# A change to a kernel

A Trainium2 kernel in raw Bass. Each change is traced through the code before it is run; then its result is given, and at the end why.

## The inputs

From the reference program:

~~~python
D_MODEL = 1024
BATCH = 1
SEQ = 1024
DEPTH = 1
HEAD_DIM = 64
A_GROUPS = ((128, 1), (512, 4), (2048, 16))
A_HEADS = 4
A_QKV_COLS = len(A_GROUPS) * 3 * A_HEADS * HEAD_DIM
A_OUT = A_HEADS * HEAD_DIM
B_Q_HEADS = 8
B_KV_HEADS = 2
B_GROUP = B_Q_HEADS // B_KV_HEADS
B_WINDOW = 128
B_Q_COLS = B_Q_HEADS * HEAD_DIM
B_KV_COLS = B_KV_HEADS * HEAD_DIM
M_HEADS = 4
M_HEAD_DIM = 128
M_Q_COLS = M_HEADS * M_HEAD_DIM
MEM_LEN = 256
IN_SPLITS = (A_QKV_COLS,
             A_QKV_COLS + B_Q_COLS,
             A_QKV_COLS + B_Q_COLS + B_KV_COLS,
             A_QKV_COLS + B_Q_COLS + 2 * B_KV_COLS)
IN_COLS = IN_SPLITS[-1] + M_Q_COLS
N_BRANCH = 3
D_FF = 2816
CONV_WIDTH = 3
ROPE_THETA = 500000.0
ROPE_DIM_FRAC = 4
BLOCK = 128
EPS = 1e-6
kernel_name = 'hybrid_dilated_swa_memory_convffn'
_drawn_inputs = setup_inputs
def setup_inputs(seed: int = 0) -> dict:
    key = jax.random.key(seed)
    ks = jax.random.split(key, 32)
    f32 = jnp.float32
    L = DEPTH
    def w(k, shape, fan_in):
        return jax.random.normal(k, shape, f32) * (fan_in ** -0.5)
    def gain(k, shape):
        return 1.0 + 0.02 * jax.random.normal(k, shape, f32)
    positions = (jax.random.randint(ks[2], (BATCH, 1), 0, 1024, dtype=jnp.int32)
                 + jnp.arange(SEQ, dtype=jnp.int32)[None, :])
    return {
        'x': jax.random.normal(ks[0], (BATCH, SEQ, D_MODEL), f32),
        'mem': jax.random.normal(ks[1], (BATCH, MEM_LEN, D_MODEL), f32),
        'positions': positions,
        'attn_norm': gain(ks[3], (L, D_MODEL)),
        'w_in': w(ks[4], (L, D_MODEL, IN_COLS), D_MODEL),
        'a_q_norm': gain(ks[5], (L, len(A_GROUPS), HEAD_DIM)),
        'a_k_norm': gain(ks[6], (L, len(A_GROUPS), HEAD_DIM)),
        'b_q_norm': gain(ks[7], (L, HEAD_DIM)),
        'b_k_norm': gain(ks[8], (L, HEAD_DIM)),
        'b_sinks': jax.random.normal(ks[9], (L, B_Q_HEADS), f32),
        'mem_norm': gain(ks[10], (L, D_MODEL)),
        'w_mem_kv': w(ks[11], (L, D_MODEL, 2 * M_Q_COLS), D_MODEL),
        'm_q_norm': gain(ks[12], (L, M_HEAD_DIM)),
        'm_k_norm': gain(ks[13], (L, M_HEAD_DIM)),
        'w_o_a': w(ks[14], (L, A_OUT, D_MODEL), A_OUT),
        'w_o_b': w(ks[15], (L, B_Q_COLS, D_MODEL), B_Q_COLS),
        'w_o_m': w(ks[16], (L, M_Q_COLS, D_MODEL), M_Q_COLS),
        'w_gate': w(ks[17], (L, D_MODEL, N_BRANCH * D_MODEL), D_MODEL),
        'b_gate': 0.01 * jax.random.normal(ks[18], (L, N_BRANCH * D_MODEL), f32),
        'w_out': w(ks[19], (L, D_MODEL, D_MODEL), D_MODEL),
        'ffn_norm': gain(ks[20], (L, D_MODEL)),
        'w_up': w(ks[21], (L, D_MODEL, 2 * D_FF), D_MODEL),
        'conv_w': w(ks[22], (L, CONV_WIDTH, 2 * D_FF), CONV_WIDTH),
        'conv_b': 0.01 * jax.random.normal(ks[23], (L, 2 * D_FF), f32),
        'w_down': w(ks[24], (L, D_FF, D_MODEL), D_FF),
    }
def setup_inputs(seed=0):
    import zlib
    import numpy as np
    out = dict(_drawn_inputs(seed))
    spreads = {}
    factors = {'attn_norm': 8.0,
     'a_q_norm': 8.0,
     'a_k_norm': 8.0,
     'b_q_norm': 8.0,
     'b_k_norm': 8.0,
     'b_sinks': 55.203,
     'mem_norm': 8.0,
     'm_q_norm': 8.0,
     'm_k_norm': 8.0,
     'b_gate': 33.767,
     'ffn_norm': 10.677,
     'conv_b': 20.917}
    for name, (base, spread) in spreads.items():
        noise = np.random.default_rng([zlib.crc32(name.encode()), seed]).standard_normal(out[name].shape)
        drawn = base * np.exp(spread * noise) if base else spread * noise
        out[name] = jnp.asarray(drawn.astype(out[name].dtype))
    for name, factor in factors.items():
        out[name] = (out[name] * factor).astype(out[name].dtype)
    return out
~~~

## The kernel

This version passes the check below. Parts that the changes do not touch are left out, as marked.

~~~python
import math
from collections import namedtuple
from contextlib import ExitStack
import concourse.bass as bass
import numpy as np
from concourse import mybir
F32 = mybir.dt.float32
F32R = mybir.dt.float32r
I32 = mybir.dt.int32
ALU = mybir.AluOpType
ACT = mybir.ActivationFunctionType
AX = mybir.AxisListType
# ... lines 13 to 18 left out
HALF = ROT // 2
# ... lines 20 to 91 left out
def layer(nc, x, mem, positions, attn_norm, w_in, a_q_norm, a_k_norm, b_q_norm, b_k_norm, b_sinks,
          mem_norm, w_mem_kv, m_q_norm, m_k_norm, w_o_a, w_o_b, w_o_m, w_gate, b_gate, w_out,
          ffn_norm, w_up, conv_w, conv_b, w_down, out):
    S, D = x.shape[1], x.shape[2]
    NT, NK = S // P, D // P
# ... lines 97 to 102 left out
    with ExitStack() as whole:
# ... lines 104 to 125 left out
        x1, spare = attn_out[:, 0:NT, :], attn_out[:, NT:NT + 2, :]
# ... lines 127 to 131 left out
        with ExitStack() as middle:
            taps = sb("taps", [P, 4, 2 * FF // P], ctx=middle)
            bias = sb("gate_bias", [P, 3 * NK], ctx=middle)
            x1_stats = sb("x1_stats", [P, NK + 2 * NT], ctx=middle)
            f_in = [sem(f"f_in{b}") for b in range(4)]
            out_done, x1_done, m_lo, h_lo, h_last, taps_ready = (
                sem(n) for n in ("out_done", "x1_done", "m_lo", "h_lo", "h_last", "taps_ready"))
# ... lines 139 to 153 left out
            ffn_area = sb("ffn_area", [P, NK, S], ctx=middle)
# ... lines 155 to 157 left out
            ffn = feed_forward(nc, sem, w_up, w_down, out_t, ps, act_hi, act_lo, attn_out, attn_lo, staging, taps, ffn_area,
                               late_slot, f_hi, f_lo, t_all, f_in, out_done, x1_done, m_lo, h_lo, h_last, taps_ready)
            gates_and_outputs(nc, x_t, w_gate, b_gate, w_o_a, w_o_b, w_o_m, w_out, ffn_norm, conv_w, conv_b, w_up, ps,
                              act_hi, act_lo, ident, half_power, attn_out, attn_hi, attn_lo, first_gate, first_gate_in,
                              g_raw, g_hi, g_lo, gate, bias, gates_dram, o_raw, o_hi, o_lo, merged, wo_raw, wo,
                              x1, x1_stats, spare, ffn_area, taps, f_in, out_done, x1_done, m_lo, h_lo, h_last, taps_ready, ffn)
# ... lines 164 to 174 left out
def input_projections(nc, x_t, mem_t, positions, attn_norm, w_in, a_q_norm, a_k_norm, b_q_norm, b_k_norm,
                      b_sinks, mem_norm, w_mem_kv, m_q_norm, m_k_norm, w_gate, w_raw, first_gate, first_gate_in, stats_dram, factor_dram, ps, act_hi, act_lo,
                      ident, ident_ready, half_power, attn_out, gathered_odd):
    NK, S = act_hi.shape[1], act_hi.shape[2]
    NX = 10
    inv_d = 1.0 / (NK * P)
    with ExitStack() as ctx:
# ... lines 182 to 266 left out
        def x_split(eng, n):
            eng.wait_ge(x_lo_even, (n + 1) // 2)
            eng.wait_ge(x_lo_odd, n // 2)
# ... lines 270 to 274 left out
        def x_low(eng, n):
            eng.wait_ge(x_hi, n + 1)
            hi, lo, c = (mem_hi, mem_lo, n) if n < 2 else (act_hi, act_lo, n - 2)
            eng.tensor_tensor(lo[:, :, c * P:(c + 1) * P], x_slot[n].rearrange("p (k n) -> p k n", n=P),
                              hi[:, :, c * P:(c + 1) * P].bitcast(F32), ALU.subtract
                              ).then_inc(x_lo_odd if n % 2 else x_lo_even, 1)
        def w_split(eng, n):
            on_pool, on_dve = low_count(n)
            eng.wait_ge(w_lo_pool, on_pool)
            if on_dve:
                eng.wait_ge(w_lo_dve, on_dve)
        def w_low(eng, n):
            na, nb = STAGES[n // 8][4:6]
            eng.wait_ge(w_hi_done, n + 1)
            eng.tensor_tensor(w_lo[:, n % 8, 0:na + nb], raw(n)[:, 0:na + nb],
                              w_hi[:, n % 8, 0:na + nb].bitcast(F32), ALU.subtract
# ... lines 291 to 298 left out
        def gather_from(eng, j):
            if not strided(j - 1):
                eng.wait_ge(x_hi, NX)
                x_split(eng, NX)
            eng.wait_ge(proj_done, j - 1)
        def v_wait(eng, j):
            before = units_before(j - RK + 2)
            if before:
                eng.wait_ge(pv_done, before)
# ... lines 308 to 397 left out
        def _(pool):
# ... lines 399 to 414 left out
            def x_rms(n):
                pool.wait_ge(x_sq, n + 1)
                link(pool.tensor_scalar(row_rstd[:, n:n + 1], row_sums[:, n:n + 1], inv_d, EPS, ALU.mult, ALU.add))
# ... lines 418 to 422 left out
            def norm_and_rope(j):
# ... lines 424 to 430 left out
                link(pool.tensor_scalar(head_rstd[:, i % 2, 0:nh], head_ss[:, i % 2, 0:nh], 1.0 / dh, EPS,
                                        ALU.mult, ALU.add))
# ... lines 433 to 457 left out
                pool.tensor_tensor(buf[:, :, 0:ROT], rope_a[:, 0:nh, :], rope_b[:, 0:nh, :],
                                   ALU.add).then_inc(roped, 1)
# ... lines 460 to 609 left out
        def _(dve):
# ... lines 611 to 625 left out
            def angles():
# ... lines 627 to 629 left out
                link(dve.tensor_reduce(parity[:, 1:2], prob[:, 1, 1, 0:64], AX.X, ALU.add))
                link(dve.tensor_scalar(parity[:, 0:1], parity[:, 1:2], -1.0, MASKED, ALU.mult, ALU.add))
# ... lines 632 to 645 left out
            def reduce_angles():
# ... lines 647 to 651 left out
                link(dve.tensor_scalar(turns[:, 0, :], angle[:, 0, :], 1.0 / two_pi, 0.25, ALU.mult, ALU.add))
                link(dve.tensor_scalar(turns[:, 0, :], turns[:, 0, :], magic, None, ALU.add))
                link(dve.tensor_scalar(turns[:, 1, :], angle[:, 1, :], 1.0 / two_pi, magic, ALU.mult, ALU.add))
                link(dve.tensor_scalar(turns[:, :, :], turns[:, :, :], -magic, None, ALU.add))
                for part in (part1, part2, part3):
                    link(dve.scalar_tensor_tensor(out=angle[:, :, :], in0=turns[:, :, :], scalar=-part, in1=angle[:, :, :],
                                                  op0=ALU.mult, op1=ALU.add))
                link(dve.tensor_scalar(angle[:, 0, :], angle[:, 0, :], math.pi / 2, None, ALU.add))
# ... lines 660 to 671 left out
            def sum_squares(j):
# ... lines 673 to 680 left out
                dve.tensor_reduce(head_ss[:, i % 2, 0:nh], square[:, 0:nh * dh].rearrange("p (h d) -> p h d", d=dh),
                                  AX.X, ALU.add).then_inc(ss_done, 1)
# ... lines 683 to 726 left out
            def minima(n):
# ... lines 728 to 739 left out
                for e in range(2):
                    low, _ = unit_stats(n, e)
                    start = START_MIN if kind == "A" else neg_sink[:, u + 4 * e:u + 4 * e + 1]
                    ins = dve.tensor_tensor_reduce(prob[:, n % RP, e, c0:256].rearrange("p (b n) -> p b n", n=P),
                                                   scores[:, e, c0:256].rearrange("p (b n) -> p b n", n=P), mask, 1.0, start,
                                                   ALU.add, ALU.min, low)
# ... lines 746 to 748 left out
                if kind == "B":
                    dve.wait_ge(min_done, n + 1)
                    dve.tensor_tensor(small[:, n % RP, 4:6], small[:, n % RP, 0:2], neg_sink[:, u:u + 5:4],
                                      ALU.subtract).then_inc(sink_gap, 1)
            def divide(n):
# ... lines 754 to 759 left out
                if kind == "B":
                    dve.wait_ge(sink_exp, count_b(n) + 1)
                    link(dve.tensor_tensor(small[:, n % RP, 6:8], total, small[:, n % RP, 4:6], ALU.add))
# ... lines 763 to 783 left out
            def merge_factors():
# ... lines 785 to 794 left out
                for g in range(3):
                    ins = dve.tensor_tensor(e[:, g], mx, lows[g], ALU.subtract)
# ... lines 797 to 802 left out
                link(dve.tensor_tensor(total, f[:, 0], f[:, 1], ALU.add))
                link(dve.tensor_tensor(total, total, f[:, 2], ALU.add))
# ... lines 805 to 810 left out
            def merge_use(m):
# ... lines 812 to 828 left out
                dve.tensor_tensor(dst, dst, src, ALU.add).then_inc(group_added, 1)
# ... lines 830 to 1047 left out
def gates_and_outputs(nc, x_t, w_gate, b_gate, w_o_a, w_o_b, w_o_m, w_out, ffn_norm, conv_w, conv_b, w_up, ps,
                      act_hi, act_lo, ident, half_power, attn_out, attn_hi, attn_lo, first_gate, first_gate_in,
                      g_raw, g_hi, g_lo, gate, bias, gates_dram, o_raw, o_hi, o_lo, merged, wo_raw, wo,
                      x1, x1_stats, spare, staged, taps, f_in, out_done, x1_done, m_lo, h_lo, h_last, taps_ready, ffn):
    NT, NK, D = x1.shape[1], act_hi.shape[1], x1.shape[2]
    NG, UN, NS = BR * NK, 2 * BR, 2 * NK
# ... lines 1054 to 1057 left out
    HALF = [slice(0, 512), slice(512, 1024)]
    with ExitStack() as ctx:
        def sem(name):
            return ctx.enter_context(nc.semaphore(name))
        gain, sums, rstd = x1_stats[:, 0:NK], x1_stats[:, NK:NK + NT], x1_stats[:, NK + NT:NK + 2 * NT]
# ... lines 1063 to 1071 left out
        res_in = [sem(f"res_in{t}") for t in range(NT // 2)]
# ... lines 1073 to 1076 left out
        SUMS = [(t, 0) for t in range(4)] + [(t, 1) for t in range(4)] + [(t, h) for t in range(4, NT) for h in range(2)]
# ... lines 1078 to 1081 left out
        def wait_g_low(eng, n):
            if n == 0:
                eng.wait_ge(g_lo_first, 1)
            else:
                eng.wait_ge(g_lo_done, n)
        def wo_free(eng, n):
            eng.wait_ge(out_summed, UN * (NK - 1) + (2 if n < 2 else 4 if n < 6 else UN))
            if n >= 10:
                eng.wait_ge(added, 4 * NK)
            if WO_SLOT[n] == 0:
                eng.wait_ge(m_lo, NK)
        block = ctx.enter_context(nc.Block())
        @block.sync
        def _(sp):
# ... lines 1096 to 1144 left out
            for n in range(NS):
# ... lines 1146 to 1148 left out
                if 6 <= n < 6 + NT:
# ... lines 1150 to 1159 left out
            for t in range(NT):
# ... lines 1161 to 1164 left out
        def _(act):
# ... lines 1166 to 1221 left out
            for t in range(NT):
# ... lines 1223 to 1232 left out
            act.wait_ge(x1_turned, NT)
            act.activation(taps[:].rearrange("p j n -> p (j n)"), ps[:, 0, 0:4 * TAPS], ACT.Copy).then_inc(taps_ready, 1)
            high(NT - 1)
            ffn.scalar(act)
        @block.gpsimd
        def _(pool):
            def low_o_weights(f, b):
                i0, tiles = O_TILES[b]
                pool.wait_ge(o_hi_done, BR * f + b + 1)
                pool.tensor_tensor(o_lo[:, i0:i0 + tiles, :], o_raw[:, i0:i0 + tiles, :],
                                   o_hi[:, i0:i0 + tiles, :].bitcast(F32), ALU.subtract).then_inc(o_lo_done, 1)
            def low_merged(f):
                pool.wait_ge(m_hi, f + 1)
                pool.tensor_tensor(act_lo[:, f, :], merged[:, f, :], act_hi[:, f, :].bitcast(F32), ALU.subtract).then_inc(m_lo, 1)
            def low_w_out(n):
                pool.wait_ge(wo_hi_done, n + 1)
                pool.tensor_tensor(wo[:, WO_SLOT[n], 1, :], wo_raw[:, n % NRAW_O, :],
                                   wo[:, WO_SLOT[n], 0, :].bitcast(F32), ALU.subtract).then_inc(wo_lo_done, 1)
            for n in range(1, NG):
                pool.wait_ge(g_hi_done, n + 1)
                pool.tensor_tensor(g_lo[:, n % 3], g_raw[:, n % 2], g_hi[:, n % 3].bitcast(F32), ALU.subtract).then_inc(g_lo_done, 1)
# ... lines 1254 to 1266 left out
            def low(t):
                pool.wait_ge(h_hi, t + 1)
                pool.tensor_tensor(act_lo[:, :, t * P:(t + 1) * P], staged[:, t % 2, :].rearrange("p (k n) -> p k n", n=P),
                                   act_hi[:, :, t * P:(t + 1) * P].bitcast(F32), ALU.subtract).then_inc(h_lo, 1)
            for t in range(NT):
                pool.wait_ge(x1_sq, t + 1)
                pool.tensor_scalar(rstd[:, t:t + 1], sums[:, t:t + 1], 1.0 / D, EPS, ALU.mult, ALU.add).then_inc(x1_rs, 1)
# ... lines 1274 to 1281 left out
        def _(dve):
            dve.wait_ge(g_hi_done, 1)
            dve.tensor_tensor(g_lo[:, 0], first_gate, g_hi[:, 0].bitcast(F32), ALU.subtract).then_inc(g_lo_first, 1)
            for i in range(AT):
                dve.wait_ge(attn_hi_done, i + 1)
                dve.tensor_tensor(attn_lo[:, i, :], attn_out[:, i, :], attn_hi[:, i, :].bitcast(F32), ALU.subtract
                                  ).then_inc(attn_lo_done, 1)
            def weigh(f, b, half):
                at = UN * f + 2 * b + half
                if half == 0:
                    dve.wait_ge(gate_in[b], 16 * (f + 1))
                dve.wait_ge(out_summed, at + 1)
                dst = merged[:, f, HALF[half]] if b == 0 else gate[:, b, HALF[half]]
                dve.tensor_tensor(dst, ps[:, 4 + at % 4, :], gate[:, b, HALF[half]], ALU.mult).then_inc(weighed, 1)
            def add(f, b, half):
# ... lines 1297 to 1300 left out
                dve.tensor_tensor(dst, dst, gate[:, b, HALF[half]], ALU.add).then_inc(added, 1)
            for f in range(NK):
                for b in range(BR):
                    for half in range(2):
                        weigh(f, b, half)
                        if b >= 1 and half == 1:
                            add(f, b, 0)
                            add(f, b, 1)
            def gained(t):
                dve.wait_ge(x1_turned, t + 1 + (t == NT - 1))
# ... lines 1311 to 1314 left out
            for n, (t, half) in enumerate(SUMS):
                if half == 0:
                    dve.wait_ge(res_in[t // 2], 32)
                dve.wait_ge(out_done, n + 1)
                dst = x1[:, t, half * 512:(half + 1) * 512]
                dve.tensor_tensor(dst, ps[:, n % 4, :], dst, ALU.add).then_inc(x1_done, 1)
# ... lines 1321 to 1326 left out
            gained(NT - 1)
            t = NT - 1
            dve.wait_ge(h_hi, t + 1)
            dve.tensor_tensor(act_lo[:, :, t * P:(t + 1) * P], staged[:, t % 2, :].rearrange("p (k n) -> p k n", n=P),
                              act_hi[:, :, t * P:(t + 1) * P].bitcast(F32), ALU.subtract).then_inc(h_last, 1)
            ffn.vector(dve)
        @block.tensor
        def _(pe):
# ... lines 1335 to 1346 left out
            for f in range(NK):
                for b in range(BR):
# ... lines 1349 to 1351 left out
                    for half in range(2):
                        at = UN * f + 2 * b + half
                        if at >= 4:
                            pe.wait_ge(weighed, at - 3)
                        for i in range(tiles):
                            for m, (w, a) in enumerate(((o_hi, attn_hi), (o_hi, attn_lo), (o_lo, attn_hi))):
                                ins = pe.matmul(ps[:, 4 + at % 4, :], w[:, i0 + i, :], a[:, t0 + i, HALF[half]],
# ... lines 1359 to 1367 left out
            def share(n, k):
# ... lines 1369 to 1373 left out
                if k == NK - 1:
                    ins.then_inc(out_done, 1)
# ... lines 1376 to 1381 left out
            for n in range(4, 2 * NT):
# ... lines 1383 to 1393 left out
            pe.wait_ge(x1_done, 2 * NT - 3)
# ... lines 1395 to 1398 left out
            turn(NT - 1)
            ffn.tensor(pe)
FeedForward = namedtuple("FeedForward", "store_x1 first_high first_low sync scalar gpsimd vector tensor_first tensor")
def feed_forward(nc, sem, w_up, w_down, out_t, ps, act_hi, act_lo, attn_out, attn_lo, staging, taps, ffn_area, late_slot,
                 f_hi, f_lo, t_all, f_in, out_done, x1_done, m_lo, h_lo, h_last, taps_ready):
    NK, S, NT = act_hi.shape[1], act_hi.shape[2], 8
    FT = w_down.shape[1] // P
    H = S // 2
    HALF = [slice(0, H), slice(H, S)]
    z_dram = nc.dram_tensor("z", (FT, P, S), F32, kind="Internal").ap()
    x1_dram = nc.dram_tensor("x1_kept", (NT, P, S), F32, kind="Internal").ap()
    w_hi_done, w_lo_done, s_added, p_done = (sem(n) for n in ("fw_hi_done", "fw_lo_done", "s_added", "p_done"))
# ... lines 1411 to 1417 left out
    sums_raw = ffn_area[:, 6:8, :].rearrange("p a (b n) -> p (a b) n", b=2)
    z_raw = sums_raw
    s1, u2, u3 = (staging[:, i * H:(i + 1) * H] for i in range(3))
    conv = attn_out[:, NT:NT + 2, :]
# ... lines 1422 to 1427 left out
    PLAIN = 2
    GROUPS = [[(0, 0), (1, 0), (0, 1), (1, 1)], [(0, 0), (0, 1), (1, 0), (1, 1)]]
    GROUP_BANK = [[1, 2, 3, 0], [4, 5, 6, 7]]
    A11, A12, A22, S1, S2, S3, S4 = range(7)
    P1, P6, P5, P2, P7, P4, P3 = range(7)
    def done(p, i):
        return 4 * p + i + 1 if p < PLAIN else 4 * PLAIN + 7 * (p - PLAIN) + i + 1
    CAST_ORDER = {0: ("tile0", "tile1"), 1: ("A1", "A22", "A21"), 2: ("S2", "S34", "A1", "S1", "A22")}
    LATER = ("S12", "A1", "A22", "S34")
    def cast_count(p, part):
        if p < 3:
            return sum(len(CAST_ORDER[m]) for m in range(p)) + CAST_ORDER[p].index(part) + 1
        return sum(len(CAST_ORDER[m]) for m in range(3)) + 4 * (p - 3) + LATER.index(part) + 1
    def raw_tile(p, e):
        return ffn_area[:, 2 + 2 * (p % 2) + e, :]
    def wait_raw(eng, p, e):
        eng.wait_ge(f_in[2 * (p % 2) + e], 16 * (p // 2 + 1))
    def copied_count(p):
        return 4 * PLAIN + p - PLAIN + 1
    U2, C11, U3, U4, C22, C21, C12 = range(1, 8)
    LAST_READ = {P6: U2, P5: C22, P2: C11, P7: U3, P4: C21, P3: C12}
    def summed_count(p, which):
        return 7 * (p - PLAIN) + which
    def bank_of(p, i):
        return (7 * (p - PLAIN) + i) % 8
    def bank(p, i):
        return ps[:, bank_of(p, i), :]
    def bank_read(eng, p, i):
        if i == P1:
            eng.wait_ge(copied, copied_count(p))
        else:
            eng.wait_ge(summed, summed_count(p, LAST_READ[i]))
    PARTS = {"tile0": (0, 0, S), "tile1": (1, 0, S), "A1": (0, 0, S), "A21": (1, 0, H), "A22": (1, H, S)}
    PLACE = {"A1": (A11, A12), "A22": (A22, A22), "A21": (S1, S1), "S1": (S1, S1), "S2": (S2, S2), "S12": (S1, S2),
             "S34": (S3, S4)}
    def part_source(p, part):
        if part in PARTS:
            e, lo, hi = PARTS[part]
            return raw_tile(p, e)[:, lo:hi]
        a, b = PLACE[part]
        return sums_raw[:, a - S1:b - S1 + 1, :].rearrange("p a n -> p (a n)")
    def part_place(p, part, parts, first):
        if p == 0:
            return first[:, PARTS[part][0], :]
        a, b = PLACE[part]
        return parts[:, a:b + 1, :].rearrange("p a n -> p (a n)")
    def wd_slot(k):
        if k < 3:
            return attn_lo[:, 2 * k, :], attn_lo[:, 2 * k + 1, :]
        if k < 9:
            j, m = (k - 3) // 2, (k - 3) % 2
            return tuple(t_all[:, j, w, 2 * m:2 * m + 2, :].rearrange("p a n -> p (a n)") for w in range(2))
        if k < 17:
            return act_hi[:, k - 9, :], act_lo[:, k - 9, :]
        if k < 20:
            i = 2 * (k - 17)
            return tuple(f[:, i:i + 2, :].rearrange("p a n -> p (a n)") for f in (f_hi, f_lo))
        if k == 20:
            return late_slot[:, 0, :], late_slot[:, 1, :]
        return attn_lo[:, 8, :], attn_lo[:, 9, :]
    def wd_free(eng, k):
        if k < 3:
            eng.wait_ge(t_lo_done, 8)
        elif k < 9:
            eng.wait_ge(p_done, done(FT - 1, P7))
        elif k < 20:
            eng.wait_ge(p_done, done(FT - 1, P3))
        elif k == 20:
            eng.wait_ge(tapped, 4 * FT)
        else:
            eng.wait_ge(z_out, 16 * FT)
    def wd_raw(k):
        return ffn_area[:, 2 + k % 4, :]
    WD_LOADS = [6, 6, 5, 5]
    def z_place_free(eng, m):
        if m >= 2:
            h, k = (m - 2) // FT, (m - 2) % FT
            if k < FT - 2:
                eng.wait_ge(k_done, (FT - 2) * h + k + 1)
            else:
                eng.wait_ge(y_done, 8 * (h + 1))
    def kept(t):
        return ffn_area[:, 2 + t, :]
    BANK = [(bank_of(FT - 1, 0) - 1 + i) % 8 for i in range(8)]
    def store_x1(sp, t):
        sp.dma_start(x1_dram[t], attn_out[:, t, :]).then_inc(x1_out, 16)
    def sync(sp):
        def load_up(p):
            last = {0: "tile1", 1: "A21"}
            sp.wait_ge(w_lo_done, cast_count(p - 2, last.get(p - 2, "A22")))
            for e in range(2):
                load_w_up(sp, w_up, ffn_area, p, e, f_in)
        def store_z(p):
            sp.wait_ge(z_done, p + 1)
            sp.dma_start(z_dram[p], conv[:, 0, :]).then_inc(z_out, 16)
        def load_wd(k):
            if k < 4:
                sp.wait_ge(w_lo_done, cast_count(FT - 2 + k // 2, "A22"))
            else:
                sp.wait_ge(wd_lo_done, k - 3)
            sp.dma_start(wd_raw(k), w_down[0, k * P:(k + 1) * P, :]).then_inc(f_in[k % 4], 16)
        def load_z(m):
            h, k = m // FT, m % FT
            sp.wait_ge(z_out, 16 * (k + 1))
            if m < 4:
                sp.wait_ge(w_lo_done, cast_count(FT - 1, "S34"))
            else:
                sp.wait_ge(z_lo_done, m - 3)
            sp.dma_start(z_raw[:, m % 4, :], z_dram[k, :, HALF[h]]).then_inc(z_in[m % 4], 16)
        def load_kept(h, t):
            if h == 0:
                sp.wait_ge(wd_lo_done, 4 * (WD_LOADS[t] - 1) + t + 1)
            else:
                sp.wait_ge(stored, 16 * 8)
            sp.dma_start(kept(t), x1_dram[4 * h + t]).then_inc(f_in[t], 16)
        def store_out(h, i):
            t, half = i // 2, i % 2
            sp.wait_ge(y_added, 8 * h + i + 1)
            sp.dma_start(out_t[4 * h + t][:, HALF[half]], kept(t)[:, HALF[half]]).then_inc(stored, 16)
        load_up(2)
        load_up(3)
        store_z(0)
        sp.wait_ge(x1_out, 16 * NT)
        for p in range(4, FT):
            load_up(p)
            store_z(p - 3)
        store_z(FT - 3)
        for k in range(2):
            load_wd(k)
        for m in range(2):
            load_z(m)
        for k in range(2, 4):
            load_wd(k)
        store_z(FT - 2)
        for m in range(2, 4):
            load_z(m)
        store_z(FT - 1)
        for k in range(4, FT):
            load_wd(k)
            load_z(k)
        for t in (2, 3, 0, 1):
            load_kept(0, t)
        for m in range(FT, FT + 4):
            load_z(m)
        for i in range(8):
            store_out(0, i)
        for m in range(FT + 4, 2 * FT):
            load_z(m)
            if m == FT + 8:
                for t in range(4):
                    load_kept(1, t)
        for i in range(8):
            store_out(1, i)
        sp.wait_ge(stored, 16 * 16)
    def high(act, p, part):
        act.activation(part_place(p, part, f_hi, first_hi), part_source(p, part), ACT.Copy).then_inc(w_hi_done, 1)
    def first_high(act, e):
        wait_raw(act, 0, e)
        high(act, 0, ("tile0", "tile1")[e])
    def scalar(act):
        def copy_group(p, g):
            e, half = GROUPS[p][g]
            act.wait_ge(p_done, done(p, g))
            if p == 0:
                if e == 0:
                    act.wait_ge(h_lo, NT - 1)
                else:
                    act.wait_ge(h_last, 1)
            else:
                act.wait_ge(tapped, 4 * (p - 1) + (2 if e else 4))
            act.activation(u[:, e, HALF[half]], ps[:, GROUP_BANK[p][g], :], ACT.Copy).then_inc(copied, 1)
        def t_high(j, r):
            act.wait_ge(t_made, 10 * r + (4, 8, 6, 10)[j])
            if j == 2:
                act.wait_ge(p_done, done(0, 3))
            if j == 3:
                act.wait_ge(p_done, done(1, 3))
                dst, src = act_hi[:, 2 * r:2 * r + 2, HALF[1]], t4_raw[:, r]
            else:
                dst, src = t_all[:, j, 0, 2 * r:2 * r + 2, :], (t1_raw, t2_raw, t3_raw)[j]
            act.activation(dst, src, ACT.Copy).then_inc(t_hi_done, 1)
        def cast(p, part):
            if part in PARTS:
                wait_raw(act, p, PARTS[part][0])
            else:
                act.wait_ge(s_added, 4 * (p - PLAIN) + (1 if part == "S1" else 3 if part in ("S2", "S12") else 4))
            if p == 1:
                act.wait_ge(out_done, 2 * NT)
            elif p == 2:
                if part in ("A1", "S1", "A22"):
                    act.wait_ge(p_done, done(1, 1 if part == "A1" else 3))
            else:
                act.wait_ge(p_done, done(p - 1, {"S12": P5, "A1": P2, "A22": P4, "S34": P3}[part]))
            high(act, p, part)
        def first_copy(p):
            act.wait_ge(p_done, done(p, P1))
            if p > PLAIN:
                act.wait_ge(summed, summed_count(p - 1, C11))
            act.activation(s1, bank(p, P1), ACT.Copy).then_inc(copied, 1)
        def own_tap(p, e):
            feature = p + e * FT
            if p < PLAIN:
                act.wait_ge(copied, 4 * p + 4)
            elif e == 1:
                act.wait_ge(summed, summed_count(p, C21))
            else:
                act.wait_ge(summed, summed_count(p, C12))
            if p >= 1:
                if e == 1:
                    act.wait_ge(z_done, p)
                else:
                    act.wait_ge(z_out, 16 * p)
            act.activation(conv[:, e, :], u[:, e, :], ACT.Identity, scale=taps[:, 2, feature:feature + 1],
                           bias=taps[:, 3, feature:feature + 1]).then_inc(tap2_done, 1)
        def silu(p):
            act.wait_ge(tapped, 4 * p + 4)
            act.activation(conv[:, 0, :], conv[:, 0, :], ACT.Silu).then_inc(silu_done, 1)
        def z_high(m):
            act.wait_ge(z_in[m % 4], 16 * (m // 4 + 1))
            z_place_free(act, m)
            if m < 2:
                act.wait_ge(t_lo_done, 8)
            act.activation(z_hi[:, m % 2, :], z_raw[:, m % 4, :], ACT.Copy).then_inc(z_hi_done, 1)
        def wd_high(k):
            act.wait_ge(f_in[k % 4], 16 * (FT // 2 + k // 4 + 1))
            wd_free(act, k)
            act.activation(wd_slot(k)[0], wd_raw(k), ACT.Copy).then_inc(wd_hi_done, 1)
        act.wait_ge(taps_ready, 1)
        copy_group(0, 0)
        for part in CAST_ORDER[1]:
            cast(1, part)
        copy_group(0, 1)
        t_high(0, 0)
        copy_group(0, 2)
        t_high(1, 0)
        copy_group(0, 3)
        t_high(2, 0)
        cast(2, "S2")
        cast(2, "S34")
        own_tap(0, 1)
        own_tap(0, 0)
        t_high(0, 1)
        t_high(2, 1)
        t_high(1, 1)
        cast(2, "A1")
        silu(0)
        for g in range(4):
            copy_group(1, g)
        cast(2, "S1")
        cast(2, "A22")
        for r in range(2):
            t_high(3, r)
        for p in range(PLAIN, FT):
            if p >= 3:
                cast(p, "S34")
# ... lines 1683 to 1691 stand in the diff
        for k in range(2):
            wd_high(k)
        z_high(0)
        wd_high(2)
        z_high(1)
        own_tap(FT - 1, 1)
        own_tap(FT - 1, 0)
        silu(FT - 1)
        for k in range(3, FT):
            wd_high(k)
            z_high(k - 1)
        for m in range(FT - 1, 2 * FT):
            z_high(m)
    def low(pool, p, part):
        pool.wait_ge(w_hi_done, cast_count(p, part))
        pool.tensor_tensor(part_place(p, part, f_lo, first_lo), part_source(p, part),
# ... lines 1708 to 1713 stand in the diff
            pool.wait_ge(t_hi_done, n)
            if j == 3:
                dst, hi, src = (a[:, 2 * r:2 * r + 2, HALF[1]] for a in (act_lo, act_hi)), None, t4_raw[:, r]
                dst, hi = dst
            else:
# ... lines 1719 to 1739 stand in the diff
                               ).then_inc(z_lo_done, 1)
# ... lines 1741 to 1747 stand in the diff
        low(pool, 2, "S34")
        t_low(0, 1)
        t_low(2, 1)
        t_low(1, 1)
        for part in ("A1", "S1", "A22"):
            low(pool, 2, part)
        t_low(3, 0)
        t_low(3, 1)
        for p in range(PLAIN, FT):
# ... lines 1757 to 1763 stand in the diff
            z_low(m)
    def vector(dve):
        def combine(r):
            a, b = slice(2 * r, 2 * r + 2), slice(4 + 2 * r, 6 + 2 * r)
            hi, lo = act_hi[:].bitcast(F32), act_lo[:].bitcast(F32)
            at = 10 * r
            def step(n, out, x, y, op):
                ins = dve.tensor_tensor(out, x, y, op)
                ins.then_inc(t_made, 1)
            if r == 1:
                dve.wait_ge(t_lo_done, 1)
            step(1, t1_raw, hi[:, a, HALF[1]], hi[:, a, HALF[0]], ALU.subtract)
            step(2, low_raw, lo[:, a, HALF[1]], lo[:, a, HALF[0]], ALU.subtract)
            if r == 1:
                dve.wait_ge(t_lo_done, 3)
            step(3, t3_raw, hi[:, b, HALF[1]], hi[:, a, HALF[1]], ALU.subtract)
            dve.wait_ge(t_made, at + 2)
            step(4, t1_raw, t1_raw, low_raw, ALU.add)
            step(5, t2_raw, lo[:, b, HALF[1]], lo[:, a, HALF[1]], ALU.subtract)
            dve.wait_ge(t_made, at + 5)
            step(6, t3_raw, t3_raw, t2_raw, ALU.add)
            dve.wait_ge(t_made, at + 6)
            step(7, t2_raw, t3_raw, hi[:, a, HALF[0]], ALU.add)
            dve.wait_ge(t_made, at + 7)
            step(8, t2_raw, t2_raw, lo[:, a, HALF[0]], ALU.add)
            dve.wait_ge(t_made, at + 8)
            step(9, t4_raw[:, r], t2_raw, hi[:, b, HALF[0]], ALU.subtract)
            dve.wait_ge(t_made, at + 9)
            step(10, t4_raw[:, r], t4_raw[:, r], lo[:, b, HALF[0]], ALU.subtract)
        def other_taps(p, e):
            dst, src, feature = conv[:, e, :], u[:, e, :], p + e * FT
            at = 4 * p + (0 if e else 2)
            dve.wait_ge(tap2_done, 2 * p + (1 if e else 2))
            dve.scalar_tensor_tensor(out=dst[:, 1:S], in0=src[:, 0:S - 1], scalar=taps[:, 1, feature:feature + 1],
                                     in1=dst[:, 1:S], op0=ALU.mult, op1=ALU.add).then_inc(tapped, 1)
            dve.wait_ge(tapped, at + 1)
            dve.scalar_tensor_tensor(out=dst[:, 2:S], in0=src[:, 0:S - 2], scalar=taps[:, 0, feature:feature + 1],
                                     in1=dst[:, 2:S], op0=ALU.mult, op1=ALU.add).then_inc(tapped, 1)
        def product(p):
            dve.wait_ge(silu_done, p + 1)
            dve.wait_ge(tapped, 4 * p + 2)
            dve.tensor_tensor(conv[:, 0, :], conv[:, 0, :], conv[:, 1, :], ALU.mult).then_inc(z_done, 1)
        def u2_sum(p):
            dve.wait_ge(copied, copied_count(p))
            dve.wait_ge(p_done, done(p, P6))
            dve.tensor_tensor(u2, bank(p, P6), s1, ALU.add).then_inc(summed, 1)
        def c11_sum(p):
            dve.wait_ge(p_done, done(p, P2))
            dve.tensor_tensor(u[:, 0, HALF[0]], bank(p, P2), s1, ALU.add).then_inc(summed, 1)
        def u3_u4_sums(p):
            dve.wait_ge(p_done, done(p, P7))
            dve.wait_ge(summed, summed_count(p, U2))
            dve.tensor_tensor(u3, bank(p, P7), u2, ALU.add).then_inc(summed, 1)
            dve.wait_ge(summed, summed_count(p, U3))
            dve.tensor_tensor(u2, bank(p, P5), u2, ALU.add).then_inc(summed, 1)
        def c22_sum(p):
            dve.tensor_tensor(u[:, 1, HALF[1]], bank(p, P5), u3, ALU.add).then_inc(summed, 1)
        def c21_sum(p):
            dve.wait_ge(p_done, done(p, P4))
            dve.tensor_tensor(u[:, 1, HALF[0]], u3, bank(p, P4), ALU.subtract).then_inc(summed, 1)
        def c12_sum(p):
            dve.wait_ge(p_done, done(p, P3))
            dve.wait_ge(summed, summed_count(p, U4))
            dve.tensor_tensor(u[:, 0, HALF[1]], bank(p, P3), u2, ALU.add).then_inc(summed, 1)
        def wd_low(k):
            hi, lo = wd_slot(k)
            dve.wait_ge(wd_hi_done, k + 1)
            dve.tensor_tensor(lo, wd_raw(k), hi.bitcast(F32), ALU.subtract).then_inc(wd_lo_done, 1)
        def add(h, i):
            t, half = i // 2, i % 2
            if half == 0:
                dve.wait_ge(f_in[t], 16 * (FT // 2 + WD_LOADS[t] + h + 1))
            dve.wait_ge(y_done, 8 * h + i + 1)
            dst = kept(t)[:, HALF[half]]
            dve.tensor_tensor(dst, ps[:, BANK[i], :], dst, ALU.add).then_inc(y_added, 1)
        dve.wait_ge(taps_ready, 1)
        dve.wait_ge(h_lo, NT - 1)
        dve.wait_ge(h_last, 1)
        dve.wait_ge(x1_out, 16 * NT)
        for r in range(2):
            combine(r)
        for e in (1, 0):
            other_taps(0, e)
        product(0)
        for p in range(PLAIN, FT):
            if p > PLAIN:
                c12_sum(p - 1)
            other_taps(p - 1, 1)
# ... lines 1852 to 1857 stand in the diff
            c21_sum(p)
        for k in range(3):
            wd_low(k)
        c12_sum(FT - 1)
        for e in (1, 0):
            other_taps(FT - 1, e)
        product(FT - 1)
        for k in range(3, FT):
            wd_low(k)
        for h in range(2):
            for i in range(8):
                add(h, i)
    def block_product(pe, out, w_at, acts, start=True, stop=True):
        for k in range(4):
            a_hi, a_lo = acts(k)
            w_hi, w_lo = w_at(k)
            for i, (w, a) in enumerate(((w_hi, a_hi), (w_hi, a_lo), (w_lo, a_hi))):
                ins = pe.matmul(out, w, a, start=(start and k == 0 and i == 0), stop=(stop and k == 3 and i == 2))
        return ins
    def act_at(depth, half):
        return lambda k: (act_hi[:, 4 * depth + k, HALF[half]], act_lo[:, 4 * depth + k, HALF[half]])
    def t_at(j):
        if j == 3:
            return act_at(0, 1)
        return lambda k: (t_all[:, j, 0, k, :], t_all[:, j, 1, k, :])
    def slot_at(slot):
        return lambda k: (f_hi[:, slot, k * P:(k + 1) * P], f_lo[:, slot, k * P:(k + 1) * P])
    def first_at(e, depth):
        cols = [slice((4 * depth + k) * P, (4 * depth + k + 1) * P) for k in range(4)]
        return lambda k: (first_hi[:, e, cols[k]], first_lo[:, e, cols[k]])
    def group(pe, p, g):
        e, half = GROUPS[p][g]
        if p == 0:
            pe.wait_ge(w_lo_done, cast_count(0, ("tile0", "tile1")[e]))
        else:
            pe.wait_ge(w_lo_done, cast_count(1, ("A1", "A21")[e]))
        out = ps[:, GROUP_BANK[p][g], :]
        for depth in range(2):
            w_at = first_at(e, depth) if p == 0 else slot_at(((A11, A12), (S1, A22))[e][depth])
            ins = block_product(pe, out, w_at, act_at(depth, half), depth == 0, depth == 1)
        ins.then_inc(p_done, 1)
    def tensor_first(pe):
        pe.wait_ge(h_lo, 4)
        pe.wait_ge(x1_done, 14)
        group(pe, 0, 0)
    def tensor(pe):
        pe.wait_ge(x1_done, 15)
        group(pe, 0, 1)
        pe.wait_ge(h_lo, NT - 1)
        pe.wait_ge(h_last, 1)
        pe.wait_ge(x1_done, 16)
        group(pe, 0, 2)
        pe.wait_ge(taps_ready, 1)
        group(pe, 0, 3)
        for g in range(4):
            group(pe, 1, g)
        def weights_ready(p, part):
            pe.wait_ge(w_lo_done, cast_count(p, part))
        def bank_ready(p, i):
            if p == PLAIN:
                pe.wait_ge(copied, 4 if bank_of(p, i) < 4 else 4 + bank_of(p, i) - 3)
            elif i > P1:
                bank_read(pe, p - 1, i - 1)
            elif p == PLAIN + 1:
                pe.wait_ge(copied, 4 * PLAIN)
            else:
                bank_read(pe, p - 2, P3)
        def product(p, i, slot, acts):
            bank_ready(p, i)
            block_product(pe, bank(p, i), slot_at(slot), acts).then_inc(p_done, 1)
        for p in range(PLAIN, FT):
            later = p > PLAIN
            weights_ready(p, "A1")
            product(p, P1, A11, act_at(0, 0))
            weights_ready(p, "S12" if later else "S2")
            if not later:
                pe.wait_ge(t_lo_done, 6)
            product(p, P6, S2, t_at(1))
            if not later:
                weights_ready(p, "S1")
            product(p, P5, S1, t_at(0))
            product(p, P2, A12, act_at(1, 0))
            weights_ready(p, "S34")
# ... lines 1941 to 2001 left out
~~~

## The check

Each version is built for the chip and then run in the instruction-level simulator with its race detector on. The run must end, and the outputs must be finite and agree with the reference within bounds. A version can fail by a data race, a semaphore race, a deadlock, NaN or inf, wrong values, a read of memory that it has not written, or a refusal by the build. The simulator fills memory that was never written with NaN and refuses most reads of bytes that still belong to an earlier tile.

## Change 1, to the kernel above

~~~diff
--- before.py
+++ after.py
@@ -1683,9 +1683,9 @@
             own_tap(p - 1, 1)
             first_copy(p)
             own_tap(p - 1, 0)
+            silu(p - 1)
             if p + 1 < FT:
                 cast(p + 1, "S12")
-            silu(p - 1)
             if p + 1 < FT:
                 cast(p + 1, "A1")
                 cast(p + 1, "A22")
@@ -1708,6 +1708,21 @@
                            part_place(p, part, f_hi, first_hi).bitcast(F32), ALU.subtract).then_inc(w_lo_done, 1)
     def first_low(pool, e):
         low(pool, 0, ("tile0", "tile1")[e])
+    def add_weights(eng, p):
+        for e in range(2):
+            wait_raw(eng, p, e)
+        if p == PLAIN:
+            eng.wait_ge(out_done, 2 * NT)
+        else:
+            eng.wait_ge(w_lo_done, cast_count(p - 1, "S34" if p - 1 > PLAIN else "S1"))
+        a1, a2 = raw_tile(p, 0), raw_tile(p, 1)
+        at = 4 * (p - PLAIN)
+        eng.tensor_tensor(sums_raw[:, 0, :], a2[:, HALF[0]], a2[:, HALF[1]], ALU.add).then_inc(s_added, 1)
+        eng.tensor_tensor(sums_raw[:, 2, :], a1[:, HALF[0]], a2[:, HALF[0]], ALU.subtract).then_inc(s_added, 1)
+        eng.wait_ge(s_added, at + 1)
+        eng.tensor_tensor(sums_raw[:, 1, :], sums_raw[:, 0, :], a1[:, HALF[0]], ALU.subtract).then_inc(s_added, 1)
+        eng.wait_ge(s_added, at + 3)
+        eng.tensor_tensor(sums_raw[:, 3, :], a1[:, HALF[1]], sums_raw[:, 1, :], ALU.subtract).then_inc(s_added, 1)
     def gpsimd(pool):
         def t_low(j, r):
             n = {(0, 0): 1, (1, 0): 2, (2, 0): 3, (0, 1): 4, (2, 1): 5, (1, 1): 6, (3, 0): 7, (3, 1): 8}[j, r]
@@ -1719,21 +1734,6 @@
                 dst, hi = (t_all[:, j, w, 2 * r:2 * r + 2, :] for w in (1, 0))
                 src = (t1_raw, t2_raw, t3_raw)[j]
             pool.tensor_tensor(dst, src, hi.bitcast(F32), ALU.subtract).then_inc(t_lo_done, 1)
-        def add_weights(p):
-            for e in range(2):
-                wait_raw(pool, p, e)
-            if p == PLAIN:
-                pool.wait_ge(out_done, 2 * NT)
-            else:
-                pool.wait_ge(w_lo_done, cast_count(p - 1, "S34" if p - 1 > PLAIN else "S1"))
-            a1, a2 = raw_tile(p, 0), raw_tile(p, 1)
-            at = 4 * (p - PLAIN)
-            pool.tensor_tensor(sums_raw[:, 0, :], a2[:, HALF[0]], a2[:, HALF[1]], ALU.add).then_inc(s_added, 1)
-            pool.tensor_tensor(sums_raw[:, 2, :], a1[:, HALF[0]], a2[:, HALF[0]], ALU.subtract).then_inc(s_added, 1)
-            pool.wait_ge(s_added, at + 1)
-            pool.tensor_tensor(sums_raw[:, 1, :], sums_raw[:, 0, :], a1[:, HALF[0]], ALU.subtract).then_inc(s_added, 1)
-            pool.wait_ge(s_added, at + 3)
-            pool.tensor_tensor(sums_raw[:, 3, :], a1[:, HALF[1]], sums_raw[:, 1, :], ALU.subtract).then_inc(s_added, 1)
         def z_low(m):
             pool.wait_ge(z_hi_done, m + 1)
             pool.tensor_tensor(z_lo[:, m % 2, :], z_raw[:, m % 4, :], z_hi[:, m % 2, :].bitcast(F32), ALU.subtract
@@ -1741,7 +1741,7 @@
         for part in CAST_ORDER[1]:
             low(pool, 1, part)
         t_low(0, 0)
-        add_weights(2)
+        add_weights(pool, 2)
         t_low(1, 0)
         t_low(2, 0)
         low(pool, 2, "S2")
@@ -1757,7 +1757,6 @@
             if p >= 3:
                 low(pool, p, "S34")
             if p + 1 < FT:
-                add_weights(p + 1)
                 for part in ("S12", "A1", "A22"):
                     low(pool, p + 1, part)
         for m in range(2 * FT):
@@ -1852,6 +1851,8 @@
             u2_sum(p)
             other_taps(p - 1, 0)
             product(p - 1)
+            if p + 1 < FT:
+                add_weights(dve, p + 1)
             c11_sum(p)
             u3_u4_sums(p)
             c22_sum(p)
~~~

### Trace

1. The diff in order.
 - `scalar`, main loop: `silu(p - 1)` moves ahead of `cast(p + 1, "S12")`. It touches `conv[:, 0]`, `tapped` and `silu_done`.
 - `add_weights` moves out of `gpsimd` and takes an `eng` argument. It touches `sums_raw` (ffn_area slots 6 and 7), the raw tiles (slots 2 to 5), `f_in`, `w_lo_done`, `s_added` and, for p == PLAIN, `out_done`.
 - The Pool prologue calls `add_weights(pool, 2)`.
 - The Pool loop loses `add_weights(p + 1)`.
 - The DVE loop gains `add_weights(dve, p + 1)` between `product(p - 1)` and `c11_sum(p)`.

2. Names and operands. `wait_raw`, `HALF`, `raw_tile`, `sums_raw`, `cast_count` and `s_added` all belong to `feed_forward`, outside the nested functions. The operands are fp32 in SBUF over all partitions, with no PSUM and no quadrant mismatch, so DVE may run them. FT = 2816/128 = 22, so DVE now builds sums for 3..21.

3. Silu move. `silu(p - 1)` waits `tapped >= 4(p-1)+4`, which `other_taps(p - 1, 0)` raises. On DVE that call precedes both `product(p - 1)` and the new block. It needs `tap2_done` from `own_tap(p - 1, 0)`, already issued on ACT before silu. `own_tap(p - 1, 0)` waits `z_out >= 16(p-1)`, whose last store follows `load_up(p + 1)` on sync. That load needs only casts of p-1, made in iteration p-2. ACT therefore gets through silu before S12 with no cycle.

4. Can DVE stall for ever in the new block?
 - At p = 2 it waits for `raw(3)` and `w_lo_done >= cast_count(2, "S1")` = 2+3+4 = 9. Pool's prologue supplies 9 after ACT's `cast(2, "S1")`, which comes before ACT's main loop.
 - At p = 10 it waits for `cast_count(10, "S34")`. ACT casts that at the head of iteration 10, after P3 of 9, and DVE has already passed `c12_sum(9)`, which waits for the same product.
 - At p = 20 it builds sums for 21, and `load_up(21)` needs A22 of 19, cast in iteration 18.
 - At p = 21 the guard skips it.
 PE products of p need `summed` values of p-1 or earlier and weights of p, so delaying `c11_sum(p)` blocks none of these. No deadlock appears.

5. Order of `s_added` across two engines. Pool gives 1..4 and DVE starts at 5. DVE's first increment follows `w_lo_done >= 9`. Pool reaches 9 only after `low(pool, 2, "S34")`, which needs ACT's S34 cast, which waited for 4. The two sets of increments are thus separated. Inside a block, increment at+2 may land before or after the wait for at+1 passes, but DVE is a strict FIFO queue and the first instruction supplies at+1, so the producer of `sums_raw[:, 0]` is finished. The wait for at+3 covers `sums_raw[:, 1]` likewise.

6. Overwriting `sums_raw`. For block 3, the readers S2, S34 and S1 of 2 are all within `w_lo_done >= 9`: S2 is 6, S34 is 7, A1 is 8, S1 is 9. For block 11, `cast_count(10, "S34")` is the last part of 10 and follows S12. Each Pool low follows its ACT cast through `w_hi_done`, so both readers are covered.

7. Pool's lost waits. The block carried `wait_raw` for both tiles, the `w_lo_done` wait and the `s_added` waits. `low(pool, q, "S12")` now learns of the sums through `w_hi_done`. ACT's cast waited `s_added >= 4(q-2)+3`, covering slots 0 and 1. A1 and A22 get the raw tiles through ACT's own `wait_raw`, and S34 gets all four sums because ACT waits +4. These reads after writes hold.

8. What did Pool's program order give that has no semaphore? It put all four sums of q ahead of the lows of A1 and A22. The raw tile is reused by
 `sp.wait_ge(w_lo_done, cast_count(p - 2, last.get(p - 2, "A22")))`,
 and `load_up(q + 2)` then writes `raw_tile(q, 0)` again. Before the change, the A22 low came after `add_weights(q)` on Pool. Now the readers include DVE, whose fourth instruction is
 `eng.tensor_tensor(sums_raw[:, 3, :], a1[:, HALF[1]], sums_raw[:, 1, :], ALU.subtract)`.

9. Numbers for q = 3. at = 4, and the fourth sum raises `s_added` to 8. ACT's `cast(3, "S12")` waits for 7. `LATER` is S12, A1, A22, S34, with counts 11, 12, 13, 14. ACT's A1 and A22 wait on `f_in` and on `p_done` (P2 and P4 of 2), never on 8. Only S34, count 14, waits for 8. `load_up(5)` passes at `w_lo_done >= 13` and writes ffn_area slots 4 and 5. The fourth DVE sum reads slot 4, columns 512 to 1023. Increments up to 7 order the first three sums only.

10. Does some other path order the fourth sum?
 - Sync: `load_up(5)` stands after `store_z(1)`, whose wait is `z_done >= 2`. For q in general it is `product(q - 2)`, which on DVE comes directly before `add_weights(dve, q)`. That is too early.
 - PE: P4 of q-1 waits for the bank of P7 of q-2, thus `summed` U3 of q-2, from the previous DVE iteration. For q = 3 it waits only on `copied`. P2 is no later.
 - PE's weight waits for q-1 reach `s_added` only to 4(q-3)+4, the preceding block.
 - ACT: `own_tap`, `first_copy` and `silu` in iteration q-1 wait on values that DVE raises before the new block.
 - Pool: `low` waits only on `w_hi_done`.
 No path includes the fourth sum or the later `c11_sum`. It is likely to finish long before on the clock, but nothing orders it.

11. A middle trip and the end. At q = 10, `load_up(12)` reuses slot 2 after A22 of 10 with the same gap. At q = 20, `load_wd(0)` waits `cast_count(20, "A22")` and writes slot 2, again beside the fourth sum. At q = 21, `load_wd(2)` waits for A22 of 21 but follows `load_z(0)`, which waits `cast_count(FT - 1, "S34")` on the same sync queue. That one is closed.

12. Tile 1 of each pair is read by sums one and two only, both before increment at+3, so it is safe. The p = 2 block is still on Pool, so `load_up(4)` is safe.

13. Weighing. Deadlock, uninitialised reads and `s_added` confusion close. What remains is a DMA write to `raw_tile(q, 0)` unordered with DVE's fourth read, first for q = 3 against `load_up(5)`. Values would probably still be right in time, so the race detector should be what stops it: a data race is forecast.

Verdict before the run: it fails with a data race (chance of passing: 8 in 100).

### Result

The version failed with a data race.

~~~text
RaceCondition: Single-core race (core 0)
WRITE(ffn_area) without proper synchronization with prior op READ(ffn_area) which is DVE instruction #1071, but this WRITE is only synchronized with DVE instructions through #1070. The current op is SDMA packets on HWDGE queue of SP (qSPDynamicHW) engines 0,1,2,3,4,5,6,7,8,9,10,11,12,13,14,15 (#251 on engine 0).
Prior Instruction I-11159 : DVE TensorTensor wait:S[s_added]>=7 out=[dt.float32@ffn_area_set+7680:[[8192, 128], [1, 512]]] in=[dt.float32@ffn_area_set+4608:[[8192, 128], [1, 512]], dt.float32@ffn_area_set+6656:[[8192, 128], [1, 512]]] op=AluOpType.subtract  update:S[s_added]++1
Current Instruction I-8889 :  SP DMACopy wait:S[fw_lo_done]>=13 out=[dt.float32@ffn_area_set+4096:[[8192, 128], [128, 8], [1, 128]]] in=[dt.float32@in_w_up_dram_set+640:[[5632, 128], [720896, 8], [1, 128]]] queue=qSPDynamicHW mode=Copy oob_is_err=True cce_op=AluOpType.bypass single_packet=False ant_dge_precooked=True  update:S[f_in2]+=16
~~~

## Trying a fix

Step 9 found it: I-8889, `load_up(5)`, waits only for 13, while I-11159 is DVE's fourth sum of q = 3. The sync queue must wait for that block's last `s_added`, 8 here; step 11's `load_wd(0)` needs the same kind of wait, for 76.

~~~diff
--- before.py
+++ after.py
@@ -1516,4 +1516,6 @@
             last = {0: "tile1", 1: "A21"}
             sp.wait_ge(w_lo_done, cast_count(p - 2, last.get(p - 2, "A22")))
+            if p - 2 > PLAIN:
+                sp.wait_ge(s_added, 4 * (p - 2 - PLAIN) + 4)
             for e in range(2):
                 load_w_up(sp, w_up, ffn_area, p, e, f_in)
@@ -1524,4 +1526,5 @@
             if k < 4:
                 sp.wait_ge(w_lo_done, cast_count(FT - 2 + k // 2, "A22"))
+                sp.wait_ge(s_added, 4 * (FT - 2 + k // 2 - PLAIN) + 4)
             else:
                 sp.wait_ge(wd_lo_done, k - 3)
~~~

The fourth sum raises `s_added` to the awaited count, so every refill follows its read. The new risk is a cycle: block q needs `load_up(q)` and `store_z(q - 3)`, and both stand before `load_up(q + 2)` on sync. The counts end at 80, which `load_wd(2)` and `load_wd(3)` await. Later increments follow the counted ones. A second race hidden by the first remains possible but unlikely. Chance of passing: 88 in 100.

The patched version passed the check.

The run confirms that the patched version passes the check; it was not run on a chip. The `load_up` wait cures the fault and gives up only the overlap of a refill with the fourth sum. The cause's "`load_wd(0)` needs the same kind of wait, for 76" is false: that read was already ordered. The `load_wd` waits are redundant and were not tested alone.

## Why change 1 failed

The rule comes from the code: a DMA may reuse a raw tile only after a wait that covers its last reader. Before the change Pool ran all four sums of a pass ahead of that pass's lows, so the A22 count implied that the read was over. On a chip the engines are ordered only by semaphores, so the DMA could overwrite the tile before DVE reads it; usual timing may hide this (not run).

The trace in hindsight. Steps 8 to 10 decided it, and they hold. A recount finds a false claim in step 11, which the try's cause took over: `load_wd(0)` is not unordered with the fourth sum of 20. On the sync queue it follows `store_z(FT - 3)`, that is `store_z(19)`, which waits for `z_done >= 20`. `product(19)` raises that in DVE iteration 20, after `add_weights(dve, 20)` in iteration 19, so the added 76 is redundant. The general case differs because `load_up(q + 2)` follows only `store_z(q - 2)`. For `load_wd(2)` step 11 rightly found closure in `load_z(0)`, so the added 80 is redundant there too. The passing run shows no deadlock and no `s_added` race in the patched version, in line with steps 4 and 5.

To carry over. When a block that reads a shared buffer moves to another engine, list the later instructions whose semaphore vouched for its reads through queue order, and check that each DMA reusing the buffer is still ordered after the block's last read, by its own wait or by an earlier one in its queue, and not just after an intermediate count.
